# A change to a kernel

A Trainium2 kernel in Tile. Each change is traced through the code before it is run; then its result is given, and at the end why.

## The inputs

From the reference program:

~~~python
D_MODEL = 1024
BATCH = 1
SEQ = 512
DEPTH = 2
N_MIXERS = 2
N_POOL_LAYERS = (DEPTH + 1) // 2
N_ATTN_LAYERS = DEPTH // 2
ALPHA = (2.0 * DEPTH) ** 0.25
BETA = (8.0 * DEPTH) ** -0.25
LN_EPS = 1e-5
POOL_WINDOWS = (2, 4, 8, 16)
N_GROUPS = len(POOL_WINDOWS)
GROUP_W = D_MODEL // N_GROUPS
HEAD_DIM = 64
N_HEADS = D_MODEL // (2 * HEAD_DIM)
V_DIM = 2 * HEAD_DIM
D_ATTN = N_HEADS * V_DIM
Q_BLOCK = 128
NUM_BUCKETS = 32
MAX_EXACT = NUM_BUCKETS // 2
MAX_DISTANCE = 128
D_FF = ((int(math.ceil(8 * D_MODEL / 3)) + 255) // 256) * 256
kernel_name = "hybrid_pool_diffattn_deepnorm"
_drawn_inputs = setup_inputs
def setup_inputs(seed: int = 0) -> dict:
    key = jax.random.key(seed)
    ks = jax.random.split(key, 20)
    f32 = jnp.float32
    nrm = lambda k, s: jax.random.normal(k, s, f32)
    x = nrm(ks[0], (BATCH, SEQ, D_MODEL))
    pool_w = nrm(ks[1], (N_POOL_LAYERS, N_GROUPS, GROUP_W, GROUP_W)) * (GROUP_W ** -0.5) * BETA
    pool_scale = 1.0 + 0.02 * nrm(ks[2], (N_POOL_LAYERS, D_MODEL))
    w_qk = nrm(ks[3], (N_ATTN_LAYERS, D_MODEL, 2 * D_ATTN)) * (D_MODEL ** -0.5)
    w_v = nrm(ks[4], (N_ATTN_LAYERS, D_MODEL, D_ATTN)) * (D_MODEL ** -0.5) * BETA
    w_qkv = jnp.concatenate([w_qk, w_v], axis=-1)
    w_o = nrm(ks[5], (N_ATTN_LAYERS, D_ATTN, D_MODEL)) * (D_ATTN ** -0.5) * BETA
    lam_p = 0.1 * nrm(ks[6], (N_ATTN_LAYERS, 4, HEAD_DIM))
    subln_g = 1.0 + 0.02 * nrm(ks[7], (N_ATTN_LAYERS, V_DIM))
    rel_table = 0.5 * nrm(ks[8], (NUM_BUCKETS, N_HEADS))
    w_gate = nrm(ks[9], (DEPTH, D_MODEL, D_FF)) * (D_MODEL ** -0.5) * BETA
    w_up = nrm(ks[10], (DEPTH, D_MODEL, D_FF)) * (D_MODEL ** -0.5) * BETA
    w_down = nrm(ks[11], (DEPTH, D_FF, D_MODEL)) * (D_FF ** -0.5) * BETA
    ln_mix_g = 1.0 + 0.02 * nrm(ks[12], (DEPTH, D_MODEL))
    ln_mix_b = 0.02 * nrm(ks[13], (DEPTH, D_MODEL))
    ln_ffn_g = 1.0 + 0.02 * nrm(ks[14], (DEPTH, D_MODEL))
    ln_ffn_b = 0.02 * nrm(ks[15], (DEPTH, D_MODEL))
    return {"x": x, "pool_w": pool_w, "pool_scale": pool_scale, "w_qkv": w_qkv, "w_o": w_o,
            "lam_p": lam_p, "subln_g": subln_g, "rel_table": rel_table, "w_gate": w_gate,
            "w_up": w_up, "w_down": w_down, "ln_mix_g": ln_mix_g, "ln_mix_b": ln_mix_b,
            "ln_ffn_g": ln_ffn_g, "ln_ffn_b": ln_ffn_b}
def setup_inputs(seed=0):
    import zlib
    import numpy as np
    out = dict(_drawn_inputs(seed))
    spreads = {}
    factors = {'pool_scale': 8.0, 'subln_g': 8.0}
    for name, (base, spread) in spreads.items():
        noise = np.random.default_rng([zlib.crc32(name.encode()), seed]).standard_normal(out[name].shape)
        drawn = base * np.exp(spread * noise) if base else spread * noise
        out[name] = __import__('jax').numpy.asarray(drawn.astype(out[name].dtype))
    for name, factor in factors.items():
        out[name] = (out[name] * factor).astype(out[name].dtype)
    return out
~~~

## The kernel

This version passes the check below. Parts that the changes do not touch are left out, as marked.

~~~python
import math
from contextlib import ExitStack
import ml_dtypes
import numpy as np
import concourse.bass as bass
import concourse.tile as tile
from concourse import mybir
from concourse._compat import with_exitstack
from concourse.masks import make_identity
F32 = mybir.dt.float32
F32R = mybir.dt.float32r
BF16 = mybir.dt.bfloat16
AF = mybir.ActivationFunctionType
ALU = mybir.AluOpType
P = 128
S = 512
D = 1024
FF = 2816
DEPTH = 2
KB = D // P
SB = S // P
FB = FF // P
HEADS = 8
HD = 64
WINDOWS = (2, 4, 8, 16)
GW = D // 4
# ... lines 27 to 33 left out
LINE = 640
NEAR = 512
BAND = 144
OFF = [0, 128, 384, 768]
AOFF = [896, 256, 640, 0]
AW = 1408
NSC = 1280
WBUFS = 6
# ... lines 42 to 48 stand in the diff
def trunk(ctx, tc, x, wall, pscale, lam_p, subln, table, lng, lnb, band, first, onehot, out):
    nc = tc.nc
    keep = ctx.enter_context(tc.tile_pool(name="keep", bufs=1))
    ps = ctx.enter_context(tc.tile_pool(name="ps", bufs=8, space=bass.MemoryType.PSUM))
    dram = ctx.enter_context(tc.tile_pool(name="dram", bufs=1, space=bass.MemoryType.DRAM))
    def bank(name):
        return ps.tile([P, 512], F32, tag="bank", name=name)
    xt = keep.tile([P, 2, 2, KB, 256], F32R, name="xt")
    def region(name):
        return keep.tile([P, 8192], F32R, tag="region", name=name)
    pooled = region("pooled").rearrange("p (i k t) -> p i k t", i=2, k=KB)
    ph, pl = pooled[:, 0], pooled[:, 1]
    def weight_pair(name):
        return tuple(
            keep.tile([P, 1024], F32R, tag=f"w{q}", name=f"{name}{q}", bufs=WBUFS) for q in "hl"
        )
    first_pair = weight_pair("pw0")
    res = keep.tile([P, SB, D], F32, name="res")
    def load_x(s):
        for d in range(2):
            c = slice(d * 512, (d + 1) * 512)
            nc.sync.dma_start(out=res[:, s, c], in_=x[s * P : (s + 1) * P, c])
    parts = {}
# ... lines 72 to 83 stand in the diff
            nc.scalar.mul(dst_h, src, scale)
            nc.vector.scalar_tensor_tensor(
                dst_l, src, scale, dst_h.bitcast(F32), op0=ALU.mult, op1=ALU.subtract
            )
        else:
            nc.scalar.copy(dst_h, src)
            (low or nc.vector).tensor_tensor(dst_l, src, dst_h.bitcast(F32), op=ALU.subtract)
    def ready(upto, low=None):
        while divided[0] < min(upto, total):
# ... lines 93 to 95 left out
            split(h, l, raws.pop(c), low=low)
# ... lines 97 to 103 left out
        nc.tensor.matmul(acc, ah, bh, start=start, stop=False)
        nc.tensor.matmul(acc, ah, bl, start=False, stop=False)
        nc.tensor.matmul(acc, al, bh, start=False, stop=stop)
    ident = keep.tile([P, P], F32, name="ident")
    make_identity(nc, ident)
    mhalf = keep.tile([P, 1], F32, name="mhalf")
    nc.gpsimd.memset(mhalf, -0.5)
    eps_t = keep.tile([P, 1], F32, name="eps_t")
    nc.gpsimd.memset(eps_t, EPS)
    gT = keep.tile([P, 2 * DEPTH, KB], F32, name="gT")
    bT = keep.tile([P, 2 * DEPTH, KB], F32, name="bT")
    def x_at(k, lo, hi):
        if hi - lo > 256:
            return tuple(xt[:, :, i, k, :] for i in range(2))
        a = lo // 256
        return tuple(xt[:, a, i, k, lo - 256 * a : hi - 256 * a] for i in range(2))
    def wide(acc, lo, hi):
        return acc.rearrange("p (a b) -> p a b", a=2) if hi - lo > 256 else acc[:, lo:hi]
    gbs = {}
    def load_gb(n):
        gb = keep.tile([P, 2, D], F32, tag="gb", name=f"gb{n}")
        nc.sync.dma_start(out=gb[:, 0, :], in_=lng[n : n + 1, :].broadcast_to([P, D]))
        nc.sync.dma_start(out=gb[:, 1, :], in_=lnb[n : n + 1, :].broadcast_to([P, D]))
        gbs[n] = gb
    def residual(s, d, acc, scale=ALPHA):
        z = res[:, s, d * 512 : (d + 1) * 512]
        nc.vector.scalar_tensor_tensor(z, z, scale, acc, op0=ALU.mult, op1=ALU.add)
    stats = {}
    def stat(n, s, d):
        if (n, s) not in stats:
            stats[n, s] = keep.tile([P, 2, 6], F32, tag="st", name=f"st{n}_{s}", bufs=4)
        nc.vector.bn_stats(stats[n, s][:, d, :], res[:, s, d * 512 : (d + 1) * 512])
    scales = {}
    def spread_of(n, s):
        mv = keep.tile([P, 2], F32, tag="mv", name=f"mv{n}_{s}", bufs=2)
        nc.vector.bn_aggr(mv, stats.pop((n, s)))
        rs = keep.tile([P, 1], F32, tag="rs", name=f"rs{n}_{s}", bufs=2)
        nc.vector.tensor_scalar(rs, mv[:, 1:2], scalar1=EPS, scalar2=None, op0=ALU.add)
        nc.gpsimd.tensor_tensor(rs, rs, mhalf, op=ALU.pow)
        scales[n, s] = (mv, rs)
    def norm(n, s, done=None):
        if (n, s) not in scales:
            spread_of(n, s)
        mv, rs = scales.pop((n, s))
        z = res[:, s, :]
        if not done:
            nc.vector.tensor_scalar(
                z, z, scalar1=mv[:, 0:1], scalar2=rs, op0=ALU.subtract, op1=ALU.mult
            )
            return
        gb = gbs[n]
        halves = [slice(d * 512, (d + 1) * 512) for d in range(2)]
        for c in halves:
            nc.vector.scalar_tensor_tensor(
                z[:, c], z[:, c], mv[:, 0:1], gb[:, 0, c], op0=ALU.subtract, op1=ALU.mult
            )
        for c in halves:
            nc.vector.scalar_tensor_tensor(
                z[:, c], z[:, c], rs, gb[:, 1, c], op0=ALU.mult, op1=ALU.add
            )
            done(s, c)
    def affine(n, s):
        z = res[:, s, :]
        gb = gbs[n]
        nc.vector.tensor_tensor(z, z, gb[:, 0, :], op=ALU.mult)
        nc.vector.tensor_tensor(z, z, gb[:, 1, :], op=ALU.add)
    turns = {}
    def transposed(n, s):
        turns[n, s] = [bank(f"pt{n}_{s}_{i}") for i in range(2)]
        for kk in range(KB):
            nc.tensor.transpose(
                turns[n, s][kk // 4][:, kk % 4 * P : (kk % 4 + 1) * P],
# ... lines 176 to 184 stand in the diff
                    y[:, k, :],
                    pt[:, k * P : (k + 1) * P],
                    AF.Identity,
                    bias=bT[:, n, kk : kk + 1],
                    scale=gT[:, n, kk : kk + 1],
# ... lines 190 to 198 stand in the diff
        bnd = pp.tile([P, 4, BAND], BF16, name="bnd")
        nc.scalar.dma_start(out=bnd, in_=band)
        load_x(0)
        d0 = pp.tile([16, 4, 16], F32, name="d0")
        nc.scalar.dma_start(out=d0, in_=first)
        scrow = pp.tile([1, D], F32, name="scrow")
        nc.scalar.dma_start(out=scrow, in_=pscale)
        load_x(1)
# ... lines 207 to 211 left out
        tb = pp.tile([33, HEADS], F32, name="tb")
# ... lines 213 to 216 left out
        for t, src in ((gT, lng), (bT, lnb)):
            nc.sync.dma_start(out=t, in_=src.rearrange("n (k p) -> p n k", p=P))
# ... lines 219 to 225 left out
        xnh, xnl = (
            xt[:, i].rearrange("p a k s -> p (a k s)").rearrange("p (s d) -> p s d", s=SB)
            for i in range(2)
        )
        def split_x(s, d, low=None):
            c = slice(d * 512, (d + 1) * 512)
            split(xnh[:, s, c], xnl[:, s, c], res[:, s, c], low=low)
# ... lines 233 to 236 left out
        warm = bank("warm")
# ... lines 238 to 242 left out
        split(fh[:16, :, 0:16], fl[:16, :, 0:16], d0)
        split_x(0, 1)
        split(sch, scl, scrow)
        split_x(1, 0)
        nc.scalar.copy(bh[:, :, P : P + BAND], bnd)
        split_x(1, 1)
        pw = []
        def scale_weights(c):
            raw = raws[c]
            for j in range(2):
                r = raw[:, j * 512 : (j + 1) * 512].rearrange("p (k e) -> p k e", k=2)
                nc.vector.tensor_tensor(
# ... lines 255 to 257 left out
                    op=ALU.mult,
                )
        def pool_weights(c):
            h, l = weight_pair(f"pw{c}") if c else first_pair
            split(h, l, raws.pop(c))
# ... lines 263 to 274 left out
        def low(t, ks):
            for k in ks:
                g = k // 2
                o = made[0, g][:, (k % 2) * 256 : (k % 2 + 1) * 256]
                if t == 0:
                    mm(o, xk(xnh, 0, k), fh[:, g, :], start=k % 2 == 0, stop=False)
                    mm(o, xk(xnh, 0, k), fl[:, g, :], start=False, stop=False)
                    mm(o, xk(xnl, 0, k), fh[:, g, :], start=False, stop=False)
                else:
                    mm(o, xk(xnh, 1, k), bh[:, g, 0:256], start=False, stop=False)
                    mm(o, xk(xnl, 1, k), bh[:, g, 0:256], start=False, stop=k % 2 == 1)
# ... lines 286 to 303 left out
        def mixed(s, *ds):
# ... lines 305 to 307 left out
            for g in [2 * d + i for d in ds for i in range(2)]:
                h, l = pw[g // 2]
                o = acc[g // 2][:, (g % 2) * GW : (g % 2 + 1) * GW]
                for k in range(2):
                    kk = 2 * g + k
                    c0 = (g % 2) * 512 + k * GW
# ... lines 314 to 329 left out
        for g in range(4):
            made[1, g] = bank(f"pool1_{g}")
# ... lines 332 to 353 left out
        tbh = pp.tile([33, HEADS], F32R, name="tbh")
        tbl = pp.tile([33, HEADS], F32R, name="tbl")
        ohr = pp.tile([33, NEAR], F32R, name="ohr")
        split(tbh, tbl, tb)
        nc.scalar.copy(ohr, oh_)
# ... lines 359 to 361 left out
        lines_bank = bank("lines")
        mm(lines_bank[:HEADS], tbh, ohr, start=True, stop=False)
        mm(lines_bank[:HEADS], tbl, ohr, start=False, stop=True)
# ... lines 365 to 370 left out
        turned(0, 0)
        summed(2, 1)
        spread_of(0, 2)
        turned(0, 1)
# ... lines 375 to 381 left out
        line = pp.tile([HEADS, LINE], F32, name="line")
        far = pp.tile([HEADS, 1], F32, name="far")
        nc.gpsimd.memset(line[:, NEAR:], 0.0)
        nc.scalar.copy(far, lines_bank[:HEADS, NEAR - 1 :])
        nc.scalar.activation(
            line[:, :NEAR], lines_bank[:HEADS], AF.Identity, bias=far, scale=-1.0
        )
        nc.scalar.dma_start(out=lines, in_=line)
        load_gb(0)
    base = [2]
    ROWS = [slice(k, k + n) for k, n in PAIRS]
# ... lines 393 to 411 stand in the diff
            held = [fetched[0] - divided[0]]
            def fetch_item(j):
                p, i = items[j]
                w = 512 * PAIRS[i][1]
                t = keep.tile([P, 1024], F32, tag="raw", name=f"r{layer}_{j}", bufs=RAWS)[:, :w]
                src = {"P1": 0, "P2": 2, "Q3": 3}
                if p in src:
                    nc.sync.dma_start(out=t, in_=block(i, src[p]))
                else:
                    m = {"Q5": 0, "P6": 3, "P7": 1, "Q4": 2}[p]
                    nc.sync.dma_start(out=t, in_=tsum[m, i, :, :w])
                drops[j] = t
            def refill():
                while held[0] < RAWS:
                    if fetched[0] < c1:
                        fetch(fetched[0] + 1)
                    elif fetched_items[0] < len(items):
                        fetch_item(fetched_items[0])
                        fetched_items[0] += 1
# ... lines 431 to 459 stand in the diff
                for d in pair if kind == "sum" else (c,):
                    uses[d] = (kind, j)
            halves = {j: parts[c0 + j] for j in range(divided[0] - c0)}
            finished = set(halves)
# ... lines 464 to 473 stand in the diff
                    if kind == "sum":
                        tt(t, raws[pair[0]], raws[pair[1]], op=ALU.add)
                    elif kind == "cast":
                        halves[j] = weight_pair(f"g{layer}_{j}")
# ... lines 478 to 484 stand in the diff
                            raws.pop(d)
                            held[0] -= 1
            def ahead(upto):
                advance(upto)
                if upto > len(chunks):
                    prepare(upto - len(chunks), upto - len(chunks))
            def product(acc, j, lo, hi):
                h, l = halves[j]
                for k in range(KB):
                    mm3(
                        wide(acc, lo, hi),
                        (h[:, k * P : (k + 1) * P], l[:, k * P : (k + 1) * P]),
                        x_at(k, lo, hi),
                        k == 0,
                        k == KB - 1,
                    )
            def gated(f, pg, pu):
                sg = keep.tile([P, S], F32, tag="y", name=f"sg{layer}_{f}", bufs=2)
                nc.scalar.activation(sg, pg, AF.Silu)
                tt(hid[:, f, :], sg, pu, op=ALU.mult)
            def quarter(a, i, b):
# ... lines 506 to 539 stand in the diff
                yield
            terms = {}
# ... lines 542 to 595 stand in the diff
                for g in list(behind):
                    if next(g, g) is g:
                        behind.remove(g)
            def split_item(j):
                w = 512 * PAIRS[items[j][1]][1]
                h, l = (t[:, :w] for t in weight_pair(f"d{layer}_{j}"))
                split(h, l, drops.pop(j))
                made[j] = (h, l)
            def left(j):
# ... lines 605 to 607 left out
                t = xs[:, j // 2 % 4, :, o : o + m, :]
                if p in ("P7", "Q3"):
                    nc.gpsimd.dma_start(out=t.bitcast(F32), in_=ssum[:, 0 if p == "P7" else 1, :, r, :])
                else:
                    q = slice(r.start + HALF, r.stop + HALF)
                    src = {
                        "P1": hid[:, r, :256], "Q5": hid[:, r, 256:], "P6": hid[:, r, :256],
                        "P2": hid[:, q, :256], "Q4": hid[:, q, 256:],
                    }[p]
                    if p == "P6":
                        tt(src, hid[:, r, 256:], src, op=ALU.subtract)
                    split(t[:, 0], t[:, 1], src)
                made[j] += (t[:, 0], t[:, 1])
            def prepare(upto, lefts):
                while prepared[0] < min(upto, len(items)):
                    refill()
                    split_item(prepared[0])
                    held[0] -= 1
                    prepared[0] += 1
# ... lines 627 to 710 stand in the diff
                    elif p == "Q3":
                        tt(first, acc, first, op=ALU.subtract)
# ... lines 713 to 740 stand in the diff
            fetched[0] = divided[0] = c1 + FB
            def store(s, c):
                nc.sync.dma_start(out=out[s * P : (s + 1) * P, c], in_=res[:, s, c])
            def add_to(s, d, acc, scale=1.0, op=ALU.add):
                z = res[:, s, d * 512 : (d + 1) * 512]
                nc.vector.scalar_tensor_tensor(z, z, scale, acc, op0=ALU.mult, op1=op)
            def multiply(j, accs, which):
                p, i = items[j]
                wh, wl, h, l = made[j]
                first = p in ("P1", "Q5", "P2") and i == 0
                last = i == len(PAIRS) - 1
                m = PAIRS[i][1]
                for s in which:
                    for k in range(m):
                        r = slice(s * P, (s + 1) * P)
                        c = slice(k * 512, (k + 1) * 512)
                        for e, (x, y) in enumerate(((h, wh), (h, wl), (l, wh))):
                            nc.tensor.matmul(
                                accs[s], x[:, k, r], y[:, c],
                                start=first and k == 0 and e == 0,
                                stop=last and k == m - 1 and e == 2,
                                skip_group_check=True,
                            )
            tail = len(PAIRS) if final else 3
            banks = {}
            done = store if final else None
            for p in DOWN:
                j0 = DOWN.index(p) * len(PAIRS)
                if p in ("P1", "Q5", "P2"):
                    banks[p] = [bank(f"{p}_{layer}_{s}") for s in range(2)]
                accs = banks[{"P1": "P1", "Q5": "Q5", "Q3": "Q5", "P2": "P2"}.get(p, "P1")]
                together = len(PAIRS) - (tail if p == "Q4" else 0)
                for i in range(together):
                    j = j0 + i
                    prepare(j + 5, j + 4)
                    if p == "Q4":
                        if i == together - 1:
                            prepare(len(items), len(items))
                            ready(c1 + FB + 2)
# ... lines 780 to 784 left out
                    multiply(j, accs, range(2))
                for s in range(2):
                    if p == "P1":
                        add_to(s, 0, accs[s], ALPHA)
                    elif p == "Q5":
                        add_to(2 + s, 1, accs[s], ALPHA)
                    elif p == "P6":
                        add_to(s, 1, accs[s], ALPHA, op=ALU.subtract)
                    elif p == "Q3":
                        add_to(s, 1, accs[s])
                        stat(n, s, 1)
                    elif p == "P7":
                        add_to(2 + s, 1, accs[s], op=ALU.subtract)
                        stat(n, 2 + s, 1)
                    elif p == "P2":
                        add_to(s, 0, accs[s])
                        stat(n, s, 0)
                    elif p == "Q4":
# ... lines 803 to 823 left out
    def attention(late):
        n = 2
        with tc.tile_pool(name="attn", bufs=1) as ap:
# ... lines 827 to 857 left out
            whole = region("heads").rearrange("p (h i t) -> p h i t", h=HEADS, i=2)
# ... lines 859 to 928 left out
            def score_block(h, q):
                (qh, ql), (kh, kl) = qk[h, "q"], qk[h, "k"]
                mn, sm, _ = mid[h]
                w = (q + 1) * P
                wide = max(w, 256)
                accs = [bank(f"s{h}_{q}_{c}") for c in range(2)]
# ... lines 935 to 952 left out
            def combine(h, q):
                _, sm, w1 = mid[h]
# ... lines 955 to 1029 left out
            for h in range(HEADS):
# ... lines 1031 to 1039 left out
                if 0 < h <= SB:
                    affine(n - 1, h - 1)
                if h == SB + 1:
# ... lines 1043 to 1045 left out
                if h + 1 < HEADS:
                    load_bias(h + 1)
                accs = [bank(f"{nm}{h}") for nm in "qk"]
                w = take(2)
                if h == 0:
                    query(accs[0], w[0], 0, 256)
                    late()
                    query(accs[1], w[1], 0, 256)
                ready(where[0] + 1)
                query(accs[0], w[0], 256 if h == 0 else 0, 512)
                split_query(h, "q", accs[0])
                if h > 0:
                    transposed(h - 1)
                query(accs[1], w[1], 256 if h == 0 else 0, 512)
                if h == 0:
                    split_query(h, "k", accs[1])
                    start_values(1, 0)
                ready(where[0] + 2)
                if h > 0:
                    split_query(h, "k", accs[1])
# ... lines 1066 to 1071 left out
                if h == HEADS - 1:
# ... lines 1073 to 1079 left out
            combine(HEADS - 1, 3)
            ws = take(4)
            last = HEADS - 1
# ... lines 1083 to 1086 left out
            for s in range(SB):
# ... lines 1088 to 1091 left out
                for d in range(2):
                    residual(s, d, acc[d])
            ws = take(4)
            for s in range(SB):
                acc = gather(1, s, ws)
                if s == 0:
                    ready(where[0] + 1)
                for d in range(2):
# ... lines 1100 to 1115 stand in the diff
    large = MAX_EXACT + (
        np.log(nf / np.float32(MAX_EXACT)) / np.float32(math.log(MAX_DISTANCE / MAX_EXACT))
        * np.float32(NUM_BUCKETS - MAX_EXACT)
    ).astype(np.int32)
    return np.where(nn < MAX_EXACT, nn, np.minimum(large, NUM_BUCKETS - 1))
def constants():
    i = np.arange(P)[:, None]
    t = np.arange(256)[None, :]
    band = np.zeros((P, 4, BAND), np.float32)
    first = np.zeros((16, 4, 16), np.float32)
    for g, w in enumerate(WINDOWS):
# ... lines 1127 to 1130 left out
        first[:, g] = np.where((r >= 0) & (r < w), np.float32(1.0) / cnt, 0) - (r == 0)
# ... lines 1132 to 1135 left out
    return band.astype(ml_dtypes.bfloat16), first, onehot
def layout(w):
    def cols(m, width):
        k, n = m.shape
# ... lines 1140 to 1142 left out
    pieces.append(pw.reshape(2, 2, 2, P, GW).transpose(0, 3, 1, 2, 4).reshape(2, P, 1024))
    def ffn(layer):
        g = cols(w["w_gate"][layer], P)
        u = cols(w["w_up"][layer], P)
        for k in range(HALF):
            f = [k, k + HALF]
            if k in SPLIT:
                halves = [m[f][:, :, h : h + 4] for m, h in ((g, 0), (u, 0), (u, 4), (g, 4))]
                pieces.append(np.stack(halves).transpose(0, 2, 1, 3, 4).reshape(4, P, 1024))
            else:
                pieces.append(np.stack([g[f], u[f]], 1).reshape(4, P, 1024))
        d = w["w_down"][layer].reshape(2, HALF, P, 2, 512)
        for k, n in PAIRS:
            q = d[:, k : k + n].transpose(0, 3, 2, 1, 4)
            if n == 2:
                pieces.append(q.reshape(4, P, 1024))
            else:
                pieces.append(q.reshape(2, 2, P, 512).transpose(0, 2, 1, 3).reshape(2, P, 1024))
    ffn(0)
    qkv = w["w_qkv"][0]
    q = cols(qkv[:, :D], P).reshape(HEADS, P, 1024)
    k = cols(qkv[:, D : 2 * D], P).reshape(HEADS, P, 1024)
    v = cols(qkv[:, 2 * D :], 256)
    v = v.reshape(4, P, 2, 1024).transpose(0, 2, 1, 3)
    for h in range(HEADS):
        if h % 2 == 0:
            pieces.append(v[h // 2])
        pieces.append(np.stack([q[h], k[h]]))
    pieces.append(w["w_o"][0].reshape(HEADS, P, D))
    ffn(1)
    return np.ascontiguousarray(np.concatenate(pieces, 0))
def kernel(**inputs):
# ... lines 1175 to 1177 left out
    band, first, onehot = constants()
# ... lines 1179 to 1198 left out
    args = [
        nc.dram_tensor(n, a.shape, mybir.dt.from_np(a.dtype), kind="ExternalInput").ap()
        for n, a in arrays.items()
    ]
    args.append(nc.dram_tensor("out", (S, D), F32, kind="ExternalOutput").ap())
# ... lines 1204 to 1207 left out
~~~

## The check

Each version is built for the chip and then run in the instruction-level simulator with its race detector on. The run must end, and the outputs must be finite and agree with the reference within bounds. A version can fail by a data race, a semaphore race, a deadlock, NaN or inf, wrong values, a read of memory that it has not written, or a refusal by the build. The simulator fills memory that was never written with NaN and refuses most reads of bytes that still belong to an earlier tile. Tile gives a tile its slot at its first write; tiles of one tag take their slots in the order in which the code first writes them, while other ready work may be reordered; a deadlock over slots is found when the kernel is built. The race detector takes semaphore waits and drains, with what follows from them, as order. Queue order serves between TensorE's matmuls and transposes, except in the row-tile case below; on another engine it does not order a compute instruction's write after an earlier compute instruction's read, whatever the distance. It also counts as data races, when nothing orders them, two engines on one PSUM bank and 32-partition quadrant, reads included; two matmuls from different row tiles of one tiling mode into one bank and quadrant; and two Pool instructions in which different Q7 cores both read or both write the same 16 partitions, the cores being counted from each operand's start partition. A wait on an engine's compute instruction covers its earlier compute instructions. Most reads of SBUF or PSUM bytes last written under another tensor's name are refused, padding included.

## Change 1, to the kernel above

~~~diff
--- before.py
+++ after.py
@@ -42,7 +42,8 @@
 RAWS = 5
 HALF = FB // 2
 DOWN = ("P1", "Q5", "P6", "Q3", "P7", "P2", "Q4")
-SPLIT = (4, 5, 6, 7, 8, 9, 10)
+SPLIT = tuple(range(1, HALF))
+EARLY = (3, 2)
 GATE = ("P1", "Q5", "P6", "Q3", "P7", "P2", "Q4")
 PAIRS = [(0, 2), (2, 2), (4, 2), (6, 2), (8, 2), (10, 1)]
 @with_exitstack
@@ -72,12 +73,26 @@
     raws = {}
     fetched = [0]
     divided = [0]
-    total = wall.shape[0]
+    def sequence(layer):
+        early = EARLY[layer]
+        first, others = range(1, early + 1), range(early + 1, HALF)
+        return [k for p in zip(first, others) for k in p] + list(others)[early:]
+    def ffn_rows(layer, w):
+        early = range(1, EARLY[layer] + 1)
+        return (
+            [w + 4 * k + b for k in early for b in (0, 3)]
+            + [w + 4 * k + b for k in [0] + sequence(layer) for b in range(4)]
+            + list(range(w + 2 * FB, w + 3 * FB))
+        )
+    first_ffn, attn = 2, 2 + 3 * FB
+    second_ffn = attn + 4 * HEADS
+    rows = [0, 1] + ffn_rows(0, first_ffn) + list(range(attn, second_ffn)) + ffn_rows(1, second_ffn)
+    total = len(rows)
     def fetch(upto):
         while fetched[0] < min(upto, total):
             c = fetched[0]
             raws[c] = keep.tile([P, 1024], F32, tag="raw", name=f"raw{c}", bufs=RAWS)
-            nc.sync.dma_start(out=raws[c], in_=wall[c])
+            nc.sync.dma_start(out=raws[c], in_=wall[rows[c]])
             fetched[0] += 1
     def split(dst_h, dst_l, src, scale=1.0, low=None):
         if scale != 1.0:
@@ -176,9 +191,12 @@
                 res[:, s, kk * P : (kk + 1) * P],
                 ident,
             )
-    def turned(n, s):
+    def turned(n, s, kept=None):
         for i, pt in enumerate(turns.pop((n, s))):
-            y = keep.tile([P, 4, P], F32, tag="y", name=f"y{n}_{s}_{i}", bufs=2)
+            if kept:
+                y = kept[i][:, :, s % 2 * P : (s % 2 + 1) * P]
+            else:
+                y = keep.tile([P, 4, P], F32, tag="y", name=f"y{n}_{s}_{i}", bufs=2)
             for k in range(4):
                 kk = 4 * i + k
                 nc.scalar.activation(
@@ -190,9 +208,9 @@
                 )
             o = (s % 2) * P
             split(*(xt[:, s // 2, j, 4 * i : 4 * i + 4, o : o + P] for j in range(2)), y)
-    def turn(n, s):
+    def turn(n, s, kept=None):
         transposed(n, s)
-        turned(n, s)
+        turned(n, s, kept)
     lines = dram.tile([HEADS, LINE], F32, name="lines")
     ctx.enter_context(tc.manual_schedule())
     with tc.tile_pool(name="pool", bufs=1) as pp:
@@ -393,19 +411,21 @@
     def ffn(layer, late):
         n = 2 * layer + 1
         final = n == 2 * DEPTH - 1
+        early = EARLY[layer]
         c0 = base[0]
-        c1 = c0 + 2 * FB
+        cp = c0 + 2 * early
+        c1 = cp + 2 * FB
         tt = nc.vector.tensor_tensor
+        slow = nc.gpsimd.tensor_tensor
         with tc.tile_pool(name=f"ffn{layer}", bufs=1) as fp:
             hid = fp.tile([P, FB, S], F32, name=f"hid{layer}")
             xs = region(f"xs{layer}").rearrange("p (m i k t) -> p m i k t", m=4, i=2, k=4)
-            order = [k + j * HALF for k in range(HALF) for j in range(2)]
             tsum = dram.tile([4, len(PAIRS), P, 1024], F32, name=f"tsum{layer}")
             ssum = dram.tile([P, 2, 2, HALF, 256], F32, name=f"ssum{layer}")
             def block(i, b):
                 if PAIRS[i][1] == 2:
-                    return wall[c1 + 4 * i + b]
-                return wall[c1 + 20 + b // 2][:, (b % 2) * 512 : (b % 2 + 1) * 512]
+                    return wall[rows[c1] + 4 * i + b]
+                return wall[rows[c1] + 20 + b // 2][:, (b % 2) * 512 : (b % 2 + 1) * 512]
             items = [(p, i) for p in DOWN for i in range(len(PAIRS))]
             made, drops, prepared = {}, {}, [0, 0]
             fetched_items = [0]
@@ -431,29 +451,51 @@
                     else:
                         return
                     held[0] += 1
+            started = list(range(1, early + 1))
+            pairs = sequence(layer)
             chunks, index, steps = [], {}, []
             def step(kind, j):
                 if kind == "cast" and steps and steps[-1][0] == "low":
                     steps.insert(len(steps) - 1, (kind, j))
                 else:
                     steps.append((kind, j))
-            for k in range(HALF):
+            def whole_chunks(cs):
+                for c in cs:
+                    j = len(chunks)
+                    chunks.append((c, ()))
+                    step("cast", j)
+                    step("low", j)
+            def listed(j0, text):
+                for w in text.split(", "):
+                    steps.append((w[:-2], j0 + int(w[-1])))
+            whole_chunks(range(c0, cp))
+            index[0] = len(chunks)
+            whole_chunks(range(cp, cp + 4))
+            place = {k: cp + 4 + 4 * i for i, k in enumerate(pairs)}
+            slow_lows = set()
+            for k in pairs:
                 j0 = index[k] = len(chunks)
-                c = c0 + 4 * k
-                if k in SPLIT:
+                c = place[k]
+                if k in started:
+                    chunks += [(c, (c, c + 1)), (c, (c, c + 2)), (c + 2, ()), (c + 1, (c + 1, c + 2))]
+                    chunks += [(c, (c, c + 3))]
+                    listed(
+                        j0,
+                        "sum 0, cast 0, cast 2, sum 3, cast 3, low 0, sum 1, cast 1, low 2, "
+                        "low 1, sum 4, cast 4, low 3, low 4",
+                    )
+                    slow_lows |= {j0 + 2}
+                else:
                     chunks += [(c, ()), (c, (c, c + 1)), (c, (c, c + 2)), (c + 2, ())]
                     chunks += [(c + 1, (c + 1, c + 2)), (c + 3, ()), (c, (c, c + 3))]
                     step("cast", j0)
-                    for w in (
+                    listed(
+                        j0,
                         "low 0, sum 1, cast 1, sum 4, cast 3, cast 4, low 1, sum 2, cast 2, low 3, "
-                        "low 2, sum 6, cast 5, cast 6, low 4, low 5, low 6"
-                    ).split(", "):
-                        steps.append((w[:-2], j0 + int(w[-1])))
-                else:
-                    for i in range(4):
-                        chunks.append((c + i, ()))
-                        step("cast", j0 + i)
-                        step("low", j0 + i)
+                        "low 2, sum 6, cast 5, cast 6, low 4, low 5, low 6",
+                    )
+                    if k <= 2 * early:
+                        slow_lows |= {j0 + 5}
             uses = {}
             for kind, j in steps:
                 c, pair = chunks[j]
@@ -464,10 +506,10 @@
             while steps and steps[0][1] in finished:
                 steps.pop(0)
             steps = [w for w in steps if w[1] not in finished]
-            def advance(upto, strict=False):
+            def advance(upto):
                 upto = min(upto, len(chunks))
                 while not all(j in finished for j in range(upto)):
-                    kind, j = steps.pop(1 if strict and steps[0][1] >= upto else 0)
+                    kind, j = steps.pop(0)
                     c, pair = chunks[j]
                     refill()
                     t = raws[c]
@@ -478,7 +520,7 @@
                         nc.scalar.copy(halves[j][0], t)
                     else:
                         h, l = halves[j]
-                        tt(l, t, h.bitcast(F32), op=ALU.subtract)
+                        (slow if j in slow_lows else tt)(l, t, h.bitcast(F32), op=ALU.subtract)
                         finished.add(j)
                     for d in set((c,) + pair):
                         if uses[d] == (kind, j):
@@ -506,34 +548,25 @@
                 return xt[:, a, i, 4 * b : 4 * b + 4, :]
             def spare(row):
                 return hid[:, row : row + 2, :].rearrange("p r (a t) -> p (r a) t", a=2)
+            r0, r1, r2, r3 = spare(4), spare(15), spare(6), spare(17)
             def sums_of_x():
-                r0, r1, r2, r3 = spare(4), spare(15), spare(6), spare(17)
-                def whole(t, a, b):
-                    tt(t, quarter(a, 0, b).bitcast(F32), quarter(a, 1, b).bitcast(F32), op=ALU.add)
                 def high(m, t):
                     nc.scalar.copy(xs[:, m, 0], t)
                 def low(m, t):
                     tt(xs[:, m, 1], t, xs[:, m, 0].bitcast(F32), op=ALU.subtract)
-                whole(r2, 0, 0)
-                yield
-                whole(r3, 0, 1)
-                yield
-                whole(r0, 1, 0)
-                whole(r1, 1, 1)
-                yield
                 tt(r1, r0, r1, op=ALU.subtract)
                 high(0, r1)
+                yield
                 tt(r0, r2, r0, op=ALU.subtract)
                 high(2, r0)
+                low(0, r1)
                 yield
                 tt(r2, r1, r2, op=ALU.subtract)
                 high(1, r2)
-                low(0, r1)
+                low(2, r0)
                 yield
                 tt(r3, r3, r2, op=ALU.add)
                 high(3, r3)
-                low(2, r0)
-                yield
                 low(1, r2)
                 yield
                 low(3, r3)
@@ -542,54 +575,63 @@
             rows_of = hid.rearrange("p (j k) t -> p j k t", j=2)
             def term_slice(k):
                 return slice(k % 2 * 512, (k % 2 + 1) * 512)
+            def term_source(k):
+                if k < HALF - 1:
+                    c = rows[c1] + 4 * (k // 2)
+                    return wall[c : c + 4][:, :, term_slice(k)].rearrange("(j r) p t -> p j r t", j=2)
+                c = rows[c1] + 20
+                return wall[c : c + 2].rearrange("j p (r t) -> p j r t", r=2)
             def load_terms(k):
-                if k < HALF - 1:
-                    c = c1 + 4 * (k // 2)
-                    src = wall[c : c + 4][:, :, term_slice(k)].rearrange("(j r) p t -> p j r t", j=2)
-                else:
-                    src = wall[c1 + 20 : c1 + 22].rearrange("j p (r t) -> p j r t", r=2)
-                if k == 1:
-                    t = rows_of[:, :, 4:6, :]
-                elif k % 2 == 0 and k < HALF - 1:
+                if k % 2 == 0 and k < HALF - 1:
                     t = rows_of[:, :, 9:11, :]
+                elif k == 1:
+                    t = rows_of[:, :, 2:4, :]
+                elif k < 7:
+                    t = rows_of[:, :, 7:9, :]
                 else:
                     t = keep.tile([P, 2, 2, 512], F32, tag="gb", name=f"b{layer}_{k}")
+                src = term_source(k)
                 for j in range(2):
                     nc.gpsimd.dma_start(out=t[:, j], in_=src[:, j])
-                nc.gpsimd.dma_start(out=t[:, 0], in_=src[:, :, 1], accum_op=ALU.add)
                 terms[k] = t
+            def add_terms(k):
+                src = term_source(k)
+                nc.gpsimd.dma_start(out=terms[k][:, 0], in_=src[:, :, 1], accum_op=ALU.add)
             def sum_terms(k):
                 t = terms.pop(k)
-                tt(t[:, 1, 1], t[:, 0, 0], t[:, 1, 1], op=ALU.add)
-                tt(t[:, 1, 0], t[:, 1, 1], t[:, 1, 0], op=ALU.add)
+                slow(t[:, 1, 1], t[:, 0, 0], t[:, 1, 1], op=ALU.add)
+                slow(t[:, 1, 0], t[:, 1, 1], t[:, 1, 0], op=ALU.add)
+                yield
                 yield
                 dst = tsum[:, k // 2, :, term_slice(k)].rearrange("(j r) p t -> p j r t", j=2)
                 for j in range(2):
                     nc.scalar.dma_start(out=dst[:, j], in_=t[:, j])
-                if k + 2 < HALF - 1 and k != 1:
-                    load_terms(k + 2)
-                if k == HALF - 2:
-                    load_terms(HALF - 1)
-            summed_rows = [0]
+                following = k + 2 if k + 2 < HALF - 1 else HALF - 1 if k == HALF - 2 else None
+                if following is None:
+                    return
+                yield
+                yield
+                load_terms(following)
+                yield
+                yield
+                yield
+                add_terms(following)
             behind = []
-            def weight_sums():
-                g = sum_terms(summed_rows[0])
-                summed_rows[0] += 1
-                next(g)
-                behind.append(g)
             def sum_hidden(k):
                 first, second = hid[:, k, :256], hid[:, k, 256:]
                 a12, a22 = hid[:, k + HALF, :256], hid[:, k + HALF, 256:]
                 u = fp.tile([P, 2, 256], F32, tag="u", name=f"u{layer}_{k}", bufs=1)
                 v = fp.tile([P, 2, 2, 256], F32R, tag="v", name=f"v{layer}_{k}", bufs=2)
-                tt(u[:, 0, :], first, second, op=ALU.subtract)
-                tt(second, second, a22, op=ALU.subtract)
-                tt(u[:, 1, :], a12, first, op=ALU.subtract)
-                tt(u[:, 1, :], u[:, 1, :], second, op=ALU.add)
+                slow(u[:, 0, :], first, second, op=ALU.subtract)
+                slow(second, second, a22, op=ALU.subtract)
+                slow(u[:, 1, :], a12, first, op=ALU.subtract)
+                slow(u[:, 1, :], u[:, 1, :], second, op=ALU.add)
+                yield
                 yield
                 nc.scalar.copy(v[:, :, 0, :], u)
                 yield
-                tt(v[:, :, 1, :], u, v[:, :, 0, :].bitcast(F32), op=ALU.subtract)
+                slow(v[:, :, 1, :], u, v[:, :, 0, :].bitcast(F32), op=ALU.subtract)
+                yield
                 yield
                 nc.scalar.dma_start(out=ssum[:, :, :, k, :], in_=v.bitcast(F32))
             def catch_up():
@@ -627,84 +669,96 @@
                 while prepared[1] < min(lefts, len(items)):
                     left(prepared[1])
                     prepared[1] += 1
-            early = 3 if layer == 0 else 2
-            accs = [(bank(f"g{layer}_{f}"), bank(f"u{layer}_{f}")) for f in range(early)]
+            def both(t):
+                return t.rearrange("p (f t) -> p f t", f=2)
+            lefts = {
+                "P1": [quarter(0, i, 0) for i in range(2)],
+                "P2": [quarter(0, i, 1) for i in range(2)],
+                "Q4": [quarter(1, i, 1) for i in range(2)],
+            }
+            for m, p in enumerate(("Q5", "P6", "P7", "Q3")):
+                lefts[p] = [xs[:, m, i] for i in range(2)]
+            def part(acc, j, p):
+                h, l = halves[j]
+                xh, xl = lefts[p]
+                for f in range(2):
+                    o = acc[:, f * 256 : (f + 1) * 256]
+                    for kk in range(4):
+                        c = slice((4 * f + kk) * P, (4 * f + kk + 1) * P)
+                        for e, (w, x) in enumerate(((h, xh), (h, xl), (l, xh))):
+                            nc.tensor.matmul(
+                                o, w[:, c], x[:, kk, :],
+                                start=p in ("P1", "Q5", "P2") and f + kk + e == 0,
+                                stop=p in ("Q4", "Q3", "P2") and (f, kk, e) == (1, 3, 2),
+                                skip_group_check=True,
+                            )
+            banks = {}
+            def pool_work():
+                def whole(t, b):
+                    slow(t, quarter(0, 0, b).bitcast(F32), quarter(0, 1, b).bitcast(F32), op=ALU.add)
+                whole(r2, 0)
+                yield
+                whole(r3, 1)
+                yield
+                add_terms(0)
+                for s in range(SB):
+                    z, gb = res[:, s, :], gbs[n - 1]
+                    slow(z, z, gb[:, 0, :], op=ALU.mult)
+                    yield
+                    slow(z, z, gb[:, 1, :], op=ALU.add)
+                    if s == 1:
+                        add_terms(1)
+                    yield
             load_terms(0)
             load_terms(1)
+            side = pool_work()
+            e = 0
+            for k in started:
+                for p in ("P1", "P2"):
+                    b = "A" if p == "P1" else "B"
+                    banks[k, b] = bank(f"{b}{layer}_{k}")
+                    part(banks[k, b], e, p)
+                    if e in late:
+                        turn(n - 1, late[e], (r0, r1))
+                    ahead(e + 6)
+                    next(side, None)
+                    e += 1
             sums = sums_of_x()
-            for lo in (0, 256):
-                for f in range(early):
+            def plain(k):
+                j = index[k]
+                for f in (k, k + HALF):
+                    a = (bank(f"g{layer}_{f}"), bank(f"u{layer}_{f}"))
                     for i in range(2):
-                        product(accs[f][i], 2 * f + i, lo, lo + 256)
-                        if not lo and (f, i) in late:
-                            late[f, i]()
-                        if not lo:
-                            advance(2 * early, True)
-                    if lo:
-                        advance(2 * f + 6)
-                        gated(order[f], *accs[f])
-                        affine(n - 1, f)
+                        product(a[i], j, 0, S)
+                        j += 1
+                        next(sums, None)
+                        ahead(j + 5)
+                        next(side, None)
+                        next(side, None)
                         catch_up()
-                        if f < 2:
-                            weight_sums()
-                            next(sums)
-                        if f == 1:
-                            behind.append(sum_hidden(0))
-            def plain(f):
-                k = f // 2
-                j = index[k] + 2 * (f % 2)
-                a = (bank(f"g{layer}_{f}"), bank(f"u{layer}_{f}"))
-                for i in range(2):
-                    product(a[i], j + i, 0, S)
-                    ahead(j + i + 5)
-                    if f >= 3:
-                        next(sums, None)
-                    catch_up()
-                gated(order[f], *a)
-                if f < SB:
-                    affine(n - 1, f)
-                if f in (3, 5, 7):
-                    weight_sums()
-                if f == 3:
-                    load_terms(3)
-                if f % 2:
-                    behind.append(sum_hidden(k))
-            def strassen(k):
+                    gated(f, *a)
+                    if f == k:
+                        behind.append(sum_terms(0))
+                behind.append(sum_hidden(k))
+            def tile_of(k, i):
+                return keep.tile([P, S], F32, tag="y", name=f"sg{layer}_{k}_{i}", bufs=2)
+            def strassen(k, following):
                 names = {"P1": "A", "P6": "A", "P7": "A", "Q4": "A", "Q5": "C", "Q3": "C", "P2": "B"}
-                banks = {b: bank(f"{b}{layer}_{k}") for b in "ACB"}
-                lefts = {
-                    "P1": [quarter(0, i, 0) for i in range(2)],
-                    "P2": [quarter(0, i, 1) for i in range(2)],
-                    "Q4": [quarter(1, i, 1) for i in range(2)],
-                }
-                for m, p in enumerate(("Q5", "P6", "P7", "Q3")):
-                    lefts[p] = [xs[:, m, i] for i in range(2)]
-                rows = hid[:, k : k + HALF + 1 : HALF, :]
-                first, second = rows[:, :, :256], rows[:, :, 256:]
-                def both(t):
-                    return t.rearrange("p (f t) -> p f t", f=2)
-                def tile_of(i):
-                    return keep.tile([P, S], F32, tag="y", name=f"sg{layer}_{k}_{i}", bufs=2)
-                for j, p in enumerate(GATE):
-                    acc = banks[names[p]]
-                    h, l = halves[index[k] + j]
-                    xh, xl = lefts[p]
-                    for f in range(2):
-                        o = acc[:, f * 256 : (f + 1) * 256]
-                        for kk in range(4):
-                            c = slice((4 * f + kk) * P, (4 * f + kk + 1) * P)
-                            for e, (w, x) in enumerate(((h, xh), (h, xl), (l, xh))):
-                                nc.tensor.matmul(
-                                    o, w[:, c], x[:, kk, :],
-                                    start=p in ("P1", "Q5", "P2") and f + kk + e == 0,
-                                    stop=p in ("Q4", "Q3", "P2") and (f, kk, e) == (1, 3, 2),
-                                    skip_group_check=True,
-                                )
-                    acc = both(acc)
-                    if p == "P1":
-                        g0 = tile_of(0)
-                        nc.scalar.copy(both(g0), acc)
-                    elif p == "Q5":
+                pair = hid[:, k : k + HALF + 1 : HALF, :]
+                first, second = pair[:, :, :256], pair[:, :, 256:]
+                todo = [p for p in GATE if k not in started or p not in ("P1", "P2")]
+                for j, p in enumerate(todo):
+                    if (k, names[p]) not in banks:
+                        banks[k, names[p]] = bank(f"{names[p]}{layer}_{k}")
+                    flat = banks[k, names[p]]
+                    part(flat, index[k] + j, p)
+                    acc = both(flat)
+                    if p == "P1" or j == 0:
+                        g0 = tile_of(k, 0)
+                        nc.scalar.copy(g0, banks[k, "A"])
+                    if k in started and j == 0:
+                        tt(g0, banks[k, "B"], g0, op=ALU.add)
+                    if p == "Q5":
                         nc.scalar.copy(second, acc)
                     elif p == "P6":
                         nc.scalar.copy(first, acc)
@@ -713,28 +767,22 @@
                     elif p == "P7":
                         tt(second, second, acc, op=ALU.subtract)
                     elif p == "P2":
-                        tt(both(g0), acc, both(g0), op=ALU.add)
-                    else:
-                        g1 = tile_of(1)
+                        tt(g0, flat, g0, op=ALU.add)
+                    elif p == "Q4":
+                        g1 = tile_of(k, 1)
                         nc.scalar.activation(both(g1), acc, AF.Silu)
                     ahead(index[k] + j + 6)
                     catch_up()
-                    if p == "P2":
+                    if p == "P2" or (k in started and p == "P6"):
                         nc.scalar.activation(g0, g0, AF.Silu)
                     elif p == "Q4":
                         tt(first, both(g0), first, op=ALU.mult)
                         tt(second, both(g1), second, op=ALU.mult)
-                if k < HALF - 1:
-                    weight_sums()
                 behind.append(sum_hidden(k))
-            f = early
-            while f < FB:
-                if f // 2 in SPLIT:
-                    strassen(f // 2)
-                    f += 2
-                else:
-                    plain(f)
-                    f += 1
+                behind.append(sum_terms(following))
+            plain(0)
+            for i, k in enumerate(pairs):
+                strassen(k, i + 1)
             load_gb(n)
             while behind:
                 catch_up()
@@ -1100,16 +1148,14 @@
                     residual(s, d, acc[d], 1.0)
                     stat(n, s, d)
                 spread_of(n, s)
-                if s > 0:
+                if 0 < s < 3:
                     turn(n, s - 1)
                 norm(n, s)
                 ready(where[0] + (min(s + 1, WBUFS - 4) if s < 3 else 4))
             base[0] = where[0]
-    def later(n, s):
-        return lambda: turn(n, s)
-    ffn(0, {(0, 1): later(0, 2), (1, 0): later(0, 3)})
-    attention(later(1, 3))
-    ffn(1, {(0, 1): later(2, 3)})
+    ffn(0, {1: 2, 2: 3})
+    attention(lambda: turn(1, 3))
+    ffn(1, {0: 2, 1: 3})
 def buckets(rel):
     nn = np.maximum(rel, 0)
     nf = np.maximum(nn, 1).astype(np.float32)
~~~

### Trace

1. The diff, hunk by hunk.
 - `SPLIT`, `EARLY`: block-pair split constants, `EARLY = (3, 2)`.
 - `sequence`, `ffn_rows`, `rows`: an order of chunks; `fetch` reads `wall[rows[c]]`.
 - `turned/turn(kept)`: `y` may be a slice of given tiles instead of tag "y".
 - `ffn` head: `cp`, `c1`, `slow`; `block` uses `rows[c1]`.
 - chunk list: early chunks, chunk 0 whole, two step texts, `slow_lows`.
 - `advance`: no `strict`; some lows go to Pool.
 - `sums_of_x`: the `whole` sums move out, the yields move, `r0..r3` are hoisted (`hid` rows 4-5, 15-16, 6-7, 17-18).
 - `load_terms/add_terms/sum_terms/sum_hidden`: new rows of `hid`, more yields, Pool arithmetic.
 - main loop: `part`, `pool_work`, `plain(k)`, `strassen(k, following)`, banks A/B/C and g/u.
 - attention end and calls: `turn` of block 2 moves from `attention` into `ffn`, where that of block 3 already stood.

2. Does `rows` cover each chunk as used? For layer 0, `early` = 3: 6 early rows, then 4 × 11 = 44 gate/up rows, then 22 down rows, 72 in all. `attn = 2 + 3 * FB` = 68 is a wall row, while `c0 = base[0]` = 2 and `fetched[0] = divided[0] = c1 + FB` = 2 + 6 + 44 + 22 = 74 is a position in `rows`. The positions used before attention are 2 + 72 = 74, so they agree. `rows[c1]` = 2 + 44 = 46, the start of the down rows, and these are consecutive. `sequence(0)`: first 1,2,3, others 4..10, zipped 1,4,2,5,3,6, then 7..10: ten pairs. This closes.

3. Early products. For k = 1 the early chunks are rows w+4 (`b` = 0, P1) and w+7 (`b` = 3, P2). `part(banks[k,"A"], e, "P1")` starts bank A, and P2 starts and stops bank B. In `strassen`, `todo` for a started k is Q5, P6, Q3, P7, Q4, five entries, which matches the five chunks: (c, c+1), (c, c+2), c+2, (c+1, c+2), (c, c+3). The step order keeps `raws[c+1]` for "sum 3" until "sum 0" has read it, and c+2 is read by "cast 2" and by "sum 3". Bank count in layer 0: 6 held (A, B for three k) plus g and u is 8 of 8. This closes.

4. `turn(n - 1, late[e], (r0, r1))`. For s = 2, `s % 2 * P` = 0, and for s = 3 it is 128. `r0` is [P, 4, 256] after the rearrange, so both halves of tokens 256..511 are written, features 0..511 to `r0` and 512..1023 to `r1`. These are the values that `whole(r0, 1, 0)` and `whole(r1, 1, 1)` used to form. Both turns stand before `plain(0)`. Is `res` already multiplied by Pool's affine when blocks 2 and 3 are transposed? The third `next(side)` does only s = 0, and block 2 comes at the seventh; the late turns stand at e ≤ 2, before that call's `next`. This closes.

5. Pool operands. `slow(z, z, gb...)` and the `slow` calls of `sum_hidden` and `sum_terms` touch `res`, `hid`, `gb` and `u/v` only, all SBUF; the Skill's PSUM page forbids Pool only PSUM. `tt(g0, banks[k, "B"], g0)` has one PSUM input, on VectorE, which that page allows. This closes.

6. Weight slots. With the text "cast 0, cast 2, sum 3, cast 3, low 0", `advance(j0+1)` after product j0-5 casts chunks 0, 2 and 3, with j0-4..j0-1 unread: seven tiles in six slots. Is it a cycle? The seventh cast waits for product j0-4, whose two halves are already emitted; its PE work needs no later ScalarE instruction where the bank was evacuated earlier. No cycle shows.

7. Now `sums_of_x`, whose segments feed `xs`. Segment 1: `tt(r1, r0, r1)`, `high(0, r1)`, yield. Segment 2: `r0`, `high(2, r0)`, `low(0, r1)`, yield. Segment 3: `r2`, `high(1, r2)`, `low(2, r0)`, yield. Segment 4: `r3`, `high(3, r3)`, `low(1, r2)`, yield. Segment 5: `low(3, r3)`, then the unchanged `yield` that stands just before `terms = {}`.

 Five segments need five calls of `next(sums, None)`. Where are they? The only call is in `plain`, under `for f in (k, k + HALF)` and `for i in range(2)`. `plain` is called once, `plain(0)`: f = 0, i = 0 runs segment 1; f = 0, i = 1 segment 2; f = 11, i = 0 segment 3; f = 11, i = 1 segment 4. That is four calls. Segment 5 is not reached there.

8. Is segment 5 driven anywhere else? `catch_up` steps only `behind`, which receives `sum_terms(...)` and `sum_hidden(...)`. `next(side, None)` drives `pool_work`, which of `r0` to `r3` makes `r2` and `r3` only, and no part of `xs`. `strassen` calls `ahead` and `catch_up`, never `next(sums)`; the old `plain` called it for each f ≥ 3, and that went with the removed block. The `while behind` loop after `load_gb(n)` does not hold `sums`. So `xs[:, 3, 1]` has no writer at this stage.

9. Who reads it? `lefts` numbers ("Q5", "P6", "P7", "Q3") as m = 0..3, so Q3 takes `xs[:, 3, 0]` and `xs[:, 3, 1]`. The first `strassen(1, 1)` has Q3 third in `todo`, and `part` reads `xl` as the moving operand of `(h, xl)`. Does another write fill those bytes earlier? `left(j)` writes `xs[:, j // 2 % 4, ...]`, but only from `prepare`, and `ahead` calls `prepare` only once `upto > len(chunks)`, at the end of the gate stage. `xs` is a fresh `region("xs0")` tile in the one-slot tag "region", which earlier held `pooled`. Its slot came with `high(0, r1)`, so m = 3, i = 1 still holds bytes of the earlier tile.

10. Other places. `load_terms(3)` takes rows 7, 8, 18, 19, which overlap `r2` and `r3`. It follows `sum_terms(1)`, appended after `strassen(1, 1)`, so well after segment 4 and any use that is emitted. `load_terms(1)` uses rows 2, 3, 13, 14; `strassen(2)` is the third in `pairs` (1, 4, 2), while `sum_terms(1)` has its stores emitted within the catch-ups of `strassen(4)`. No fault is needed from these.

11. Weighing. The missing fifth `next(sums)` does not depend on schedule: Q3 of the first split pair in layer 0 multiplies with `xs[:, 3, 1]`, never written under that name and last holding `pooled`. The check refuses such a read, so it is met before any wrong value could reach `out`. The forecast is a refused read of stale bytes.

Verdict before the run: it reads memory that it has not written, or goes out of bounds (chance of passing: 4 in 100).

### Result

The version read memory that it had not written, or went out of bounds.

~~~text
RuntimeError: Attempt to read data for sbuf tensor xs0_530 (id: 70) accessed memory that's potentially conflicting with
  - pooled_64 (line 59, id: 7)
~~~

## Trying a fix

Steps 7 to 9 hold: `xs0_530` against `pooled_64` is `xs[:, 3, 1]`, and a fifth `next(sums, None)` is owed after `plain(0)`. Separately, `sum_terms` stores `t` too late: `strassen(9)`, and in layer 1 `strassen(3)`, first overwrite its `hid` rows. The store must come earlier.

~~~diff
--- before.py
+++ after.py
@@ -602,9 +602,9 @@
                 slow(t[:, 1, 1], t[:, 0, 0], t[:, 1, 1], op=ALU.add)
                 slow(t[:, 1, 0], t[:, 1, 1], t[:, 1, 0], op=ALU.add)
-                yield
-                yield
                 dst = tsum[:, k // 2, :, term_slice(k)].rearrange("(j r) p t -> p j r t", j=2)
                 for j in range(2):
                     nc.scalar.dma_start(out=dst[:, j], in_=t[:, j])
+                yield
+                yield
                 following = k + 2 if k + 2 < HALF - 1 else HALF - 1 if k == HALF - 2 else None
                 if following is None:
@@ -782,4 +782,5 @@
                 behind.append(sum_terms(following))
             plain(0)
+            next(sums, None)
             for i, k in enumerate(pairs):
                 strassen(k, i + 1)
~~~

The fifth call writes the low part before Q3 of `strassen(1, 1)`. The store now goes out at the first `catch_up`, before the Q5 copy into rows 9 and 20, or 3 and 14; later loads keep their places. ScalarE's queue now waits sooner for Pool, but on work emitted earlier. The remaining risk is a fault later in the run, such as `load_gb(n)` standing before the last `sum_terms` in the one-slot tag "gb". Chance of passing: 77 in 100.

The patched version passed the check.

The run confirms that the patched version passes in the simulator; it was not run on a chip. The fifth `next(sums, None)` cures the stale read. The moved store was not tested alone, so the run does not prove it necessary. It gives up the two steps that separated Pool's sums from ScalarE's stores. Dropping the `yield` before `low(3, r3)` would also serve. The forecast's worry over `load_gb(n)` did not show.

## Why change 1 failed

The rule, that most reads of bytes last written under another tensor's name are refused, is the check's. A segment of a generator exists in the kernel only if some `next` reaches it. In the kernel before the change, `next(sums, None)` ran twice per `plain(f)` from `f >= 3`, besides two calls in the early loop, enough to finish.

The result on a chip would be wrong too (not run): a wrong low part enters Q3. In layer 0 it is `pl` rows 6 and 7, small; in layer 1 it is the head-7 slice of `heads`, likely including full-size high parts.

The trace in hindsight. Step 10 holds for layer 0 only, as far as `sum_terms(1)` goes: in layer 1 `pairs` begins 1, 3, 2, so `sum_terms(1)` is stepped by the catch-ups of `strassen(3, 2)`, whose Q5 and P6 copies overwrite `hid` rows 3 and 14 before the code stores them to `tsum`. It also passes over `sum_terms(8)`, appended after `strassen(8, 8)`: `strassen(9, 9)` overwrites rows 9 and 20 in the same way, in both layers. The failing run stopped before either could show. Steps 7 to 9 decided the case and hold. The patched version keeps the bank count of step 3, the weight order of step 6 and the late turns of step 4 and passes with them in the simulator; step 10's order is changed there, since `sum_terms` now issues its stores in its first segment, ahead of both overwrites.

To carry over. When work is driven by `next(gen, None)` and the loops that call it are rewritten, count the generator's segments against the calls that remain before the first reader, because an unfinished generator raises no error.
